# A change to a kernel

A Trainium2 kernel in raw Bass. Each change is traced through the code before it is run; then its result is given, and at the end why.

## The inputs

From the reference program:

~~~python
D_MODEL = 2048
BATCH = 1
SEQ = 512
DEPTH = 1
CHUNK = 64
N_MIXERS = 2
EPS = 1e-6
SSM_EXPAND = 2
D_INNER = SSM_EXPAND * D_MODEL
SSM_HEADDIM = 64
SSM_HEADS = D_INNER // SSM_HEADDIM
SSM_GROUPS = 8
SSM_HEADS_PER_GROUP = SSM_HEADS // SSM_GROUPS
SSM_STATE = 128
SSM_CONV = 4
SSD_CHUNK = CHUNK
CONV_DIM = D_INNER + 2 * SSM_GROUPS * SSM_STATE
SSM_IN = D_INNER + CONV_DIM + SSM_HEADS
DT_MIN = 1e-3
DT_MAX = 1e-1
POOL_EXPAND = 2
D_POOL = POOL_EXPAND * D_MODEL
POOL_WINDOWS = (2, 4, 8, 16)
POOL_GROUPS = len(POOL_WINDOWS)
POOL_GROUP_DIM = D_POOL // POOL_GROUPS
D_MIX = D_MODEL
D_RNN = D_MIX // 2
RNN_BLOCKS = 16
RNN_BLOCK = D_RNN // RNN_BLOCKS
CONV_WIDTH = 4
LRU_C = 8.0
MLA_HEADS = 8
QK_NOPE = 128
QK_ROPE = 64
V_HEAD = 128
D_ATT = MLA_HEADS * V_HEAD
Q_LORA = 512
KV_LORA = 512
ROPE_THETA = 10000.0
Q_BLOCK = 128
IN_SPLITS = (D_RNN, D_RNN, Q_LORA, KV_LORA, QK_ROPE, D_ATT)
D_IN = D_RNN + D_RNN + Q_LORA + KV_LORA + QK_ROPE + D_ATT
ADA_SCALE = 0.5
def setup_inputs(seed=0):
    out = dict(first_inputs(seed))
    for name, value in second_inputs(seed + 1).items():
        if name != "x":
            out[name + "_2"] = value
    return out
def setup_inputs(seed=0):
    import zlib
    import numpy as np
    out = dict(_drawn_inputs(seed))
    spreads = {}
    factors = {'ssm_conv_b': 5.634,
     'b_ada_2': 5.668,
     'conv_b_2': 8.0,
     'b_rg_a_2': 200.0,
     'b_rg_x_2': 64.0,
     'q_a_norm_2': 8.0,
     'w_uq_2': 3.723,
     'kv_a_norm_2': 8.0,
     'q_norm_nope_2': 8.0,
     'q_norm_rope_2': 8.0,
     'k_norm_nope_2': 8.0,
     'k_norm_rope_2': 8.0,
     'w_rg_a_2': 2.772}
    for name, (base, spread) in spreads.items():
        noise = np.random.default_rng([zlib.crc32(name.encode()), seed]).standard_normal(out[name].shape)
        drawn = base * np.exp(spread * noise) if base else spread * noise
        out[name] = __import__('jax').numpy.asarray(drawn.astype(out[name].dtype))
    for name, factor in factors.items():
        out[name] = (out[name] * factor).astype(out[name].dtype)
    return out
~~~

## The kernel

This version passes the check below. Parts that the changes do not touch are left out, as marked.

~~~python
from contextlib import ExitStack
import numpy as np
import concourse.bass as bass
from concourse import mybir
F32 = mybir.dt.float32
F32R = mybir.dt.float32r
I32 = mybir.dt.int32
ALU = mybir.AluOpType
ACT = mybir.ActivationFunctionType
AX_X = mybir.AxisListType.X
P = 128
SEQ = 512
NT = SEQ // P
# ... lines 14 to 45 left out
RNN_BLOCKS = 8
ATT_HEADS = 8
NOPE, ROPE, VH = 128, 64, 128
QH = NOPE + ROPE
PAIRS = ATT_HEADS // 2
# ... lines 51 to 71 left out
U_OUT2 = U_PAIR + PAIRS * 4
# ... lines 73 to 93 left out
def score_bank(p, k):
    return 4 + k % 2 if p == PAIRS - 1 else 2 + k % 3
def turn_bank(p, j):
    return 6 if p == PAIRS - 1 else 5 + j % 2
# ... lines 98 to 100 left out
    def done(self, instruction):
        instruction.then_inc(self.sem, 1)
        self.n += 1
# ... lines 104 to 114 left out
def build_program(nc, x, ln_g, final_g, ssm_w_in, ssm_conv_w, ssm_conv_b, ssm_dt_bias, ssm_a_log, ssm_d,
# ... lines 116 to 119 left out
    with ctx:
# ... lines 121 to 215 left out
        ga = sb("ga", [P, RNN_BLOCKS, SEQ], F32, scope2)
# ... lines 217 to 262 left out
        gth = sb("gth", [P, 2, SEQ], F32, scope_a)
        nrm, nri = (ysq[:, k * 24:(k + 1) * 24].rearrange("p (k t h) -> p k t h", k=3, t=NT) for k in range(2))
# ... lines 265 to 295 left out
        root_asked = sem("root_asked")
        root_done = sem("root_done")
# ... lines 298 to 422 left out
        ga_tanh_ready = sem("ga_tanh_ready")
# ... lines 424 to 450 left out
        def _(sp):
# ... lines 452 to 476 left out
            def body(g, prev, cur):
                if not cur:
                    return
                for u in range(GU):
# ... lines 481 to 488 left out
                    elif p == 3:
# ... lines 490 to 601 left out
            with sp.Fori(0, PAIRS) as i:
# ... lines 603 to 631 left out
        def _(pool):
# ... lines 633 to 717 left out
            for g in range(PAIRS):
# ... lines 719 to 733 left out
        def _(act):
# ... lines 735 to 740 left out
            nc.scalar.activation(th_c[:], ones[:, 0:KB], ACT.Sqrt)
            def x_std(t):
                act.wait_ge(dve_step, (1, 2, 4, 6)[t])
                nc.scalar.activation(xrs[:, t:t + 1], xrs[:, t:t + 1], ACT.Sqrt).then_inc(root_done, 1)
# ... lines 745 to 792 left out
            def conv_tap(g, j):
# ... lines 794 to 798 left out
                elif not first:
# ... lines 800 to 892 left out
            act.wait_ge(root_asked, 1)
            nc.scalar.activation(yrs, yrs, ACT.Sqrt).then_inc(root_done, 1)
# ... lines 895 to 934 left out
            act.wait_ge(root_asked, 2)
            for r in (x1rr, x1rs):
                nc.scalar.activation(r, r, ACT.Sqrt).then_inc(root_done, 1)
# ... lines 938 to 984 left out
            def panels(part, unit, count, dst, lru=None, first=0):
                with act.Fori(first, count) as i:
                    for u in range(UPP):
# ... lines 988 to 990 left out
                        if u == UPP - 1:
# ... lines 992 to 996 left out
                                                 ).then_inc(f_bank_freed, 1)
                            if lru is not None:
                                act.wait_ge(var_ready, i + (lru + 1))
                                nc.scalar.activation(lt[4][:], lt[4][:], ACT.Sqrt).then_inc(dev_ready, 1)
                        if part == 2 and first:
                            kr_hi(u)
                        else:
                            split_hi(i * UPP + (unit + RING + u), u, i + (landed_before(unit) + 2))
                        if lru is None:
                            continue
                        j = i + lru
                        if u == 1:
                            act.wait_ge(gates_summed, i + (lru + 1))
                            nc.scalar.activation(lt[1][:], ps[:, 4, :], ACT.Tanh, bias=lc[:, 5:6], scale=0.5)
                            nc.scalar.activation(lt[2][:], ps[:, 5, :], ACT.Tanh, bias=lc[:, 6:7], scale=0.5
                                                 ).then_inc(gates_free, 1)
                            nc.scalar.activation(lt[3][:], gr[:, bass.ds(j, 1), :].rearrange("p o n -> p (o n)"),
                                                 ACT.Tanh, scale=0.5).then_inc(gates_ready, 1)
                        if u == 2:
                            act.wait_ge(logs_ready, i + (lru + 1))
                            nc.scalar.activation(lt[0][:], lt[1][:], ACT.Exp)
                            nc.scalar.activation(lt[4][:], lt[4][:], ACT.Exp).then_inc(decays_ready, 1)
            panels(0, U_RNN, 4, xr, first=1)
            panels(1, U_RNN + 16, 4, gr)
            panels(2, U_QKV, 3, qkvc, 0)
            panels(2, U_QKV, 4, qkvc, 0, first=3)
            for u in range(RING):
                split_hi(U_GA + u, u, landed_before(U_GA) + 1)
                if u in (0, 2):
                    part = u // 2
                    if part:
                        act.wait_ge(latent_added, part)
                    else:
                        act.wait_ge(rnn_done, NT)
                        act.wait_ge(f_bank_freed, 2 * (RNN_PANELS + QKV_PANELS + 1))
                    nc.scalar.activation(gr[:, 0:LORA_KB, :], qkvc[:, part * LORA_KB:(part + 1) * LORA_KB, :], ACT.Square
                                         ).then_inc(latent_squared, 1)
            panels(3, U_GA, 3, ga, 4)
            act.wait_ge(root_asked, 3)
            nc.scalar.activation(small[:, 12:24], small[:, 12:24], ACT.Sqrt).then_inc(root_done, 1)
            panels(3, U_GA, 4, ga, 4, first=3)
            act.wait_ge(rnn_done, RNN_BLOCKS)
            for b in range(LORA_KB, 2 * LORA_KB):
                make_c_hi(b)
            act.wait_ge(gains_landed, 64)
            act.wait_ge(latent_rms_ready, 1)
            def read_tile(g, t):
                bank = tile_bank(g, t)
                if t % 4 < 3:
                    act.wait_ge(tile_done, g * 6 + t - t // 4 + 1)
                else:
                    act.wait_ge(unit_used, U_PAIR + g * 4 + t // 4 * 2 + 2)
                if t < 4:
                    if g and t == 0:
                        act.wait_ge(q_turned, g)
                        act.wait_ge(rope_turned, g)
                    acc = ps[:, bank, 0:2 * QH]
                    nc.scalar.activation(q_tok[:, t, :, :].rearrange("p h n -> p (h n)"), acc, ACT.Copy,
                                         scale=rsq[:, t:t + 1])
                    nc.scalar.activation(q_sq[:, t, :, :].rearrange("p h n -> p (h n)"), acc, ACT.Square,
                                         scale=rsq[:, t:t + 1]).then_inc(tile_read, 1)
                else:
                    r = rskv[:, t - 4:t - 3]
                    nc.scalar.activation(kv_tok[g % 2][:, t - 4, :, :].rearrange("p h n -> p (h n)"),
                                         ps[:, bank, :], ACT.Copy, scale=r)
                    keys = ps[:, bank, :].rearrange("p (h n) -> p h n", h=2)[:, :, 0:NOPE]
                    nc.scalar.activation(k_sq[:, t - 4, :, :], keys, ACT.Square, scale=r).then_inc(tile_read, 1)
            def pair_hi(n):
                split_hi(U_PAIR + n, n % RING, landed_before(U_PAIR) + 1 + n // RING)
            def make_y2_hi(b):
                src = xr[:, b, :] if b < RNN_BLOCKS else ga[:, b - RNN_BLOCKS, :]
                if b >= RNN_BLOCKS:
                    act.wait_ge(head_read, b - RNN_BLOCKS + 1)
# ... lines 1070 to 1083 stand in the diff
                    nc.scalar.activation(kt[:, h, :], ps[:, bank, :], ACT.Copy, scale=gain_c[:, 1:2]
                                         ).then_inc(qk_ready, 1)
                act.wait_ge(pe_turned, g + 2)
                nc.scalar.activation(qpt[:], ps[:, QPE_BANK, :], ACT.Copy).then_inc(qk_ready, 1)
                if g + 1 < PAIRS:
                    read_tile(g + 1, 2)
            def scores(p):
                g = p + 1
                cur = g < PAIRS
                for k in range(8):
# ... lines 1094 to 1099 stand in the diff
                    if p or k >= 4:
                        act.wait_ge(prob_turned, p * 8 + k - 3)
                    nc.scalar.activation(prob[k % 4][:, 0:n], ps[:, score_bank(p, k), 0:n], ACT.Exp,
                                         bias=sm[:, 1, k:k + 1], scale=nrs[:, qb, h:h + 1],
                                         accum_out=sm[:, 2, k:k + 1]).then_inc(exp_ready, 1)
                    if k == 0:
                        if p:
                            act.wait_ge(head_read, p * 2)
                        nc.scalar.activation(gth[:], ga[:, 2 * p:2 * p + 2, :], ACT.Tanh, scale=0.5
# ... lines 1109 to 1118 stand in the diff
                    if not cur and k in (2, 4, 6):
                        pair_hi(PAIRS * 4 + 3 + k // 2)
                if cur:
                    turned(g)
            for t in range(4):
                read_tile(0, t)
            for n in range(4, 6):
                pair_hi(n)
            for t in range(4, 8):
                read_tile(0, t)
            for n in range(6, 8):
                pair_hi(n)
            act.wait_ge(mask_ready, 1)
            nc.scalar.activation(ident_r[:], ident[:], ACT.Copy)
            nc.scalar.activation(mask_r[:], maskn[:], ACT.Copy).then_inc(mask_ready, 1)
            turned(0)
            for p in range(PAIRS):
                scores(p)
            pair_hi(PAIRS * 4 + 7)
            for b in range(KB - 2, KB):
                make_y2_hi(b)
            def out2_panel(i, last, first=0):
                for u in range(first, OUT2_UPP):
                    if not last or u < OUT2_UPP - RING:
                        split_hi(i * OUT2_UPP + (U_OUT2 + RING + u), u % RING,
                                 i * (OUT2_UPP // RING) + (landed_before(U_OUT2) + 2 + u // RING))
                if last:
                    for t in range(NT):
                        act.wait_ge(o_ready, i + t + 1)
                        act.dma_start(out_tok[:, t, i * TCOL:(i + 1) * TCOL], oo[:, t, :]).then_inc(out_stored, 16)
                    return
                act.wait_ge(o_ready, i + 1)
                act.dma_start(out_tok[:, :, bass.ds(i * TCOL, TCOL)], oo[:]).then_inc(out_stored, 16)
            out2_panel(0, False, RING)
            with act.Fori(1, OUT_PANELS - 1) as i:
                out2_panel(i, False)
            out2_panel(OUT_PANELS - 1, True)
            act.wait_ge(out_stored, 16 * (OUT_PANELS + NT))
        @block.vector
        def _(dve):
            st = Steps(dve, dve_step)
            def x_var(t):
                dve.wait_ge(xss_ready, t + 1)
                st.done(nc.vector.tensor_scalar(xrs[:, t:t + 1], xss[:, t:t + 1], 1.0 / D, EPS, ALU.mult, ALU.add))
            def x_scale(t):
                dve.wait_ge(root_done, t + 1)
                st.done(nc.vector.reciprocal(xrs[:, t:t + 1], xrs[:, t:t + 1]))
                st.wait()
                for n in range(NT if t == NT - 1 else 1):
                    size = TCOL if t == NT - 1 else D
                    at = slice(n * size, (n + 1) * size)
                    nc.vector.tensor_scalar(xt[:, t, at], xt[:, t, at], xrs[:, t:t + 1], None, ALU.mult
                                            ).then_inc(x_normed, 1)
            dve.wait_ge(cols_turned, 1)
            nc.vector.tensor_copy(cols[:, 0:P], ps[:, 7, 0:P]).then_inc(cols_ready, 1)
            x_var(0)
            for t in range(1, NT):
                x_var(t)
                x_scale(t - 1)
            x_scale(NT - 1)
            dve.wait_ge(cols_ready, 1)
            def conv_and_c():
                dve.wait_ge(cols_ready, 2)
                for k in range(TAPS + 1):
                    at = ROW_CONV_W[k] if k < TAPS else ROW_CONV_B
                    st.done(nc.vector.tensor_scalar(convc[:, k, :], cols[:, at:at + CONV_BLOCKS], 0.5, None,
                                                    ALU.mult))
                dve.wait_ge(c_tanh_ready, 1)
                st.done(nc.vector.scalar_tensor_tensor(silu_c[:], th_c[:], 1.0, cols[:, ROW_C:ROW_C + KB],
                                                       ALU.add, ALU.mult))
                st.wait()
                st.done(nc.vector.tensor_scalar(silu_c[:], silu_c[:], 0.5, None, ALU.mult))
                st.wait()
# ... lines 1192 to 1341 left out
            def chunk_collect(gp, c):
# ... lines 1343 to 1346 left out
                elif c < NQ - 1:
# ... lines 1348 to 1446 left out
            mean_eps(yrs, ps[:, 4, 0:NT], D_INNER, 4 * EPS).then_inc(root_asked, 1)
            dve.wait_ge(root_done, NT + 1)
# ... lines 1449 to 1517 left out
            nc.vector.scalar_tensor_tensor(x1rr, x1gs, 1.0 / D, x1rr, ALU.mult, ALU.add).then_inc(root_asked, 1)
            dve.wait_ge(root_done, NT + 2)
# ... lines 1520 to 1530 left out
            for kb in range(KB):
                if kb == 4:
                    dve.wait_ge(root_done, NT + 3)
# ... lines 1534 to 1707 left out
            dve.sem_inc(root_asked, 1)
            panels(U_GA, 3, 4, first=2)
            dve.wait_ge(root_done, NT + 4)
# ... lines 1711 to 1724 left out
                    last = nc.vector.tensor_tensor(d[..., ROPE // 2:ROPE], temps[2], temps[3], ALU.add)
                    if d is not dst[-1]:
                        st.done(last)
                return last
            dve.wait_ge(gains_landed, 64)
            st.done(nc.vector.tensor_tensor(kr_tok[:], kr_tok[:], krs.unsqueeze(2).broadcast_to([P, NT, ROPE]),
                                            ALU.mult))
            st.wait()
            st.done(nc.vector.tensor_tensor(kr_tok[:], kr_tok[:],
                                            gain_b[:, ROPE:].unsqueeze(1).broadcast_to([P, NT, ROPE]), ALU.mult))
            st.wait()
            rotate([qpe[:, :, 0, :], qpe[:, :, 1, :]], kr_tok[:]).then_inc(kpe_ready, 1)
            def pair_lo(n):
                split_lo(U_PAIR + n, n % RING)
            def q_sums(g):
                dve.wait_ge(tile_read, g * 8 + NT)
                st.done(nc.vector.tensor_reduce(nrm[:, 0, :, :], q_sq[:, :, :, 0:NOPE], AX_X, ALU.add))
                st.done(nc.vector.tensor_reduce(nrm[:, 1, :, :], q_sq[:, :, :, NOPE:], AX_X, ALU.add))
            def k_sums(g):
                dve.wait_ge(tile_read, g * 8 + 8)
                st.done(nc.vector.tensor_reduce(nrm[:, 2, :, :], k_sq[:], AX_X, ALU.add))
                st.wait()
                st.done(mean_eps(nrm[:, 0, :, :], nrm[:, 0, :, :], NOPE))
                st.done(mean_eps(nrm[:, 1, :, :], nrm[:, 1, :, :], ROPE))
                st.done(mean_eps(nrm[:, 2, :, :], nrm[:, 2, :, :], NOPE))
                st.wait()
                dve.sem_inc(root_asked, 1)
            def by_head(ap, n):
                return ap.rearrange("p t h -> p (t h)").unsqueeze(2).broadcast_to([P, 2 * NT, n])
            def norms(g):
                dve.wait_ge(root_done, g + (NT + 5))
                st.done(nc.vector.reciprocal(nri[:], nrm[:]))
                st.wait()
                st.done(nc.vector.tensor_scalar(nrs[:], nri[:, 0, :, :], SM_SCALE, None, ALU.mult))
                st.done(nc.vector.tensor_tensor(ratio[:], nrm[:, 0, :, :], nri[:, 1, :, :], ALU.mult))
                st.wait()
            def scale_k(g):
                v_ = kv_tok[g % 2][:, :, :, 0:NOPE].rearrange("p t h n -> p (t h) n")
                nc.vector.tensor_tensor(v_, v_, by_head(nri[:, 2, :, :], NOPE), ALU.mult).then_inc(kv_normed, 1)
            def scale_qpe(g):
                dve.wait_ge(rope_turned, g + 1)
                v_ = qpe[:].rearrange("p t h n -> p (t h) n")
                nc.vector.tensor_tensor(v_, v_, by_head(ratio[:], ROPE), ALU.mult).then_inc(qpe_scaled, 1)
            def row_max(p, k):
                h, qb = head_and_rows(k)
                n = (qb + 1) * P
                dve.wait_ge(scored, p * 8 + k + 1)
                st.done(nc.vector.tensor_reduce(sm[:, 0, k:k + 1], ps[:, score_bank(p, k), 0:n], AX_X, ALU.max))
                st.wait()
                nc.vector.tensor_scalar(sm[:, 1, k:k + 1], sm[:, 0, k:k + 1], nrs[:, qb, h:h + 1], -1.0,
                                        ALU.mult, ALU.mult).then_inc(max_ready, 1)
            def scale_prob(p, k):
                dve.wait_ge(exp_ready, p * 8 + k + 1)
                st.done(nc.vector.reciprocal(sm[:, 3, k:k + 1], sm[:, 2, k:k + 1]))
                st.wait()
                n = (head_and_rows(k)[1] + 1) * P
                nc.vector.tensor_scalar(prob[k % 4][:, 0:n], prob[k % 4][:, 0:n], sm[:, 3, k:k + 1], None, ALU.mult
                                        ).then_inc(prob_ready, 1)
            def keep_prob(p, j):
                h, qb = head_and_rows(j)
                dve.wait_ge(prob_turned, p * 8 + j + 1)
                nc.vector.tensor_copy(pt[h][:, 0:qb + 1, qb * P:(qb + 1) * P],
                                      ps[:, turn_bank(p, j), 0:(qb + 1) * P].rearrange("p (k q) -> p k q", q=P)
                                      ).then_inc(pt_ready, 1)
            def head_out(p, h):
                dve.wait_ge(head_summed, p * 2 + h + 1)
                nc.vector.scalar_tensor_tensor(ga[:, p * 2 + h, :], ps[:, 7, :], 0.5, gth[:, h, :], ALU.mult, ALU.mult
                                               ).then_inc(head_read, 1)
            def make_y2_lo(b):
                src = xr[:, b, :] if b < RNN_BLOCKS else ga[:, b - RNN_BLOCKS, :]
                dve.wait_ge(y2_hi_ready, b + 1)
                nc.vector.tensor_tensor(y2_block(b, 1), src, y2_block(b, 0).bitcast(F32), ALU.subtract
                                        ).then_inc(y2_lo_ready, 1)
# ... lines 1798 to 1842 stand in the diff
                else:
                    pair_lo(PAIRS * 4 + 7)
                head_out(p, 1)
            q_sums(0)
            for n in range(4, 6):
                pair_lo(n)
            dve.wait_ge(kpe_turned, 1)
            nc.vector.tensor_copy(kpt[:], ps[:, 5, :]).then_inc(kpt_ready, 1)
            k_sums(0)
            for n in range(6, 8):
                pair_lo(n)
            norms(0)
            scale_k(0)
            scale_qpe(0)
            for p in range(PAIRS):
                scores(p)
            dve.sem_inc(z_bank_freed, NT)
            for b in range(KB - 2, KB):
                make_y2_lo(b)
            dve.sem_inc(out_stored, 16)
            def out2_panel(i, last, first=0):
                for u in range(first, OUT2_UPP):
                    if u == OUT2_UPP - 1:
                        dve.wait_ge(xo_landed, i * 16 + 16)
                        dve.wait_ge(out_stored, i * 16 + 16)
                        for t in range(NT):
                            if t < NT - 1:
                                dve.wait_ge(z_bank_done, i * (NT - 1) + t + 1)
                            else:
                                dve.wait_ge(unit_used, i * OUT2_UPP + (U_OUT2 + OUT2_UPP))
                            nc.vector.tensor_tensor(oo[:, t, :], ps[:, t, :], gateb[:, bass.ds(i * TCOL, TCOL)],
                                                    ALU.mult).then_inc(z_bank_freed, 1)
                            dve.wait_ge(z_bank_freed, i * NT + (NT + t + 1))
                            ins = nc.vector.scalar_tensor_tensor(oo[:, t, :], xo[:, t, :], x1rs[:, t:t + 1],
                                                                 oo[:, t, :], ALU.mult, ALU.add)
                            if last or t == NT - 1:
                                ins.then_inc(o_ready, 1)
                        if not last:
                            dve.wait_ge(o_ready, i + 1)
                            dve.sem_inc(xo_free, 1)
                    if not last or u < OUT2_UPP - RING:
                        split_lo(i * OUT2_UPP + (U_OUT2 + RING + u), u % RING)
            out2_panel(0, False, RING)
            with dve.Fori(1, OUT_PANELS - 1) as i:
                out2_panel(i, False)
            out2_panel(OUT_PANELS - 1, True)
        @block.tensor
        def _(pe):
            pe.wait_ge(consts_made, 1)
            def turn_x(t, kb):
                return nc.tensor.transpose(ps[:, 2 + kb % X_BANKS, t * P:(t + 1) * P],
                                           xt[:, t, kb * P:(kb + 1) * P], ident[:])
            def turn_block(kb):
                if kb >= X_BANKS:
                    pe.wait_ge(hn_lo_ready, kb - X_BANKS + 1)
                pe.wait_ge(x_normed, NT + kb // (KB // NT))
                for t in range(NT):
                    mm = turn_x(t, kb)
                mm.then_inc(x_turned, 1)
            pe.wait_ge(gain_rows_landed, GAIN_ROWS * 16)
            nc.tensor.transpose(ps[:, 7, 0:P], vrows[:, 0, :], ident[:]).then_inc(cols_turned, 1)
            for t in range(NT - 1):
                pe.wait_ge(x_normed, t + 1)
                for kb in range(X_EARLY):
                    turn_x(t, kb)
            for kb in range(X_EARLY):
                pe.wait_ge(x_normed, NT + kb // (KB // NT))
                turn_x(NT - 1, kb).then_inc(x_turned, 1)
            def turn_rows():
                pe.wait_ge(small_landed, SMALL * 16)
                pe.wait_ge(hn_lo_ready, 5)
                for t in range(1, 4):
# ... lines 1915 to 1952 left out
            def project(g, u):
                p, kq = divmod(u, UPP)
                s = u % RING
                if kq == 0:
# ... lines 1957 to 1959 left out
                    elif p == 0 and later:
                        pe.wait_ge(x_acc_freed, g * 3)
                    elif p == 1 and later:
                        pe.wait_ge(z_acc_freed, g * 2 - 1)
                    elif p == 4 and later:
# ... lines 1965 to 2171 left out
            def tile(g, t):
                q = t < 4
                if t % 4 == 0:
                    pe.wait_ge(lo_ready, U_PAIR + g * 4 + (2 if q else 4))
                    if g == 0:
                        pe.wait_ge(c_lo_ready, LORA_KB if q else 2 * LORA_KB)
                if g:
                    pe.wait_ge(tile_read, g * 8 + t - 1)
                elif t == 1:
                    pe.wait_ge(gates_free, RNN_BLOCKS + 1)
                elif t == 4:
                    pe.wait_ge(f_bank_freed, 34)
                    pe.wait_ge(latent_rms_ready, 1)
                n = 2 * QH if q else TCOL
                bank = tile_bank(g, t)
                at = slice(t % 4 * P, (t % 4 + 1) * P)
                for k in range(LORA_KB):
                    slot = k // TKT + (0 if q else 2)
                    w = [r[:, slot, k % TKT * n:(k % TKT + 1) * n] for r in (w_hi, w_lo)]
                    kb = k if q else LORA_KB + k
                    mm = three(ps[:, bank, 0:n], c_hi[:, kb, at], c_lo[:, kb, at], *w, k == 0, k == LORA_KB - 1)
                if t % 4 < 3:
                    mm.then_inc(tile_done, 1)
                else:
                    mm.then_inc(unit_used, 2)
            def score(p, j):
                if j == 0:
                    pe.wait_ge(qk_ready, 5 * p + 5)
                behind = 2 if p == PAIRS - 1 else 3
                n = (j + 1) * P
                at = slice(j * P, n)
                banks = [score_bank(p, 2 * j + h) for h in range(2)]
                for h, bank in enumerate(banks):
                    if 2 * j + h >= behind:
                        pe.wait_ge(exp_ready, p * 8 + 2 * j + h - behind + 1)
                    nc.tensor.matmul(ps[:, bank, 0:n], qt[:, h, at], kt[:, h, 0:n], start=True, stop=False)
                    nc.tensor.matmul(ps[:, bank, j * P:n], ident_r[:], mask_r[:], start=False, stop=False)
                for h, bank in enumerate(banks):
                    rows = slice(h * ROPE, (h + 1) * ROPE)
                    nc.tensor.matmul(ps[:, bank, 0:n], qpt[rows, at], kpt[rows, 0:n], start=False, stop=True
                                     ).then_inc(scored, 1)
            def turn_prob(p, j):
                qb = head_and_rows(j)[1]
                pe.wait_ge(prob_ready, p * 8 + j + 1)
                kept = p * 8 + j - (0 if p == PAIRS - 1 else 1)
                if kept > 0:
                    pe.wait_ge(pt_ready, kept)
                for kb in range(qb + 1):
                    mm = nc.tensor.transpose(ps[:, turn_bank(p, j), kb * P:(kb + 1) * P],
                                             prob[j % 4][:, kb * P:(kb + 1) * P], ident[:])
                mm.then_inc(prob_turned, 1)
            def head_sum(p, h):
                pe.wait_ge(pt_ready, p * 8 + h + 7)
                if p or h:
                    pe.wait_ge(head_read, p * 2 + h)
                for kb in range(NT):
                    mm = nc.tensor.matmul(ps[:, 7, kb * P:], kv_tok[p % 2][:, kb, h, NOPE:], pt[h][:, kb, kb * P:],
                                          start=kb == 0, stop=kb == NT - 1)
                mm.then_inc(head_summed, 1)
            def turn_q_tok(g):
                pe.wait_ge(tile_read, g * 8 + NT)
                if g:
                    pe.wait_ge(exp_ready, g * 8 - 1)
                for h, bank in enumerate(Q_BANKS):
                    for t in range(NT):
                        mm = nc.tensor.transpose(ps[:, bank, t * P:(t + 1) * P], q_tok[:, t, h, 0:NOPE], ident[:])
                mm.then_inc(q_turned, 1)
            def turn_k_tok(g):
                pe.wait_ge(kv_normed, g + 1)
                if g:
                    pe.wait_ge(exp_ready, g * 8)
                pe.wait_ge(qk_ready, 5 * g + 1)
                for h, bank in enumerate(K_BANKS):
                    for t in range(NT):
                        mm = nc.tensor.transpose(ps[:, bank, t * P:(t + 1) * P], kv_tok[g % 2][:, t, h, 0:NOPE],
                                                 ident[:])
                mm.then_inc(k_turned, 1)
            def turn_qpe(g):
                pe.wait_ge(qpe_scaled, g + 1)
                pe.wait_ge(qk_ready, 5 * g + 2)
                for t in range(NT):
                    mm = nc.tensor.transpose(ps[:, QPE_BANK, t * P:(t + 1) * P],
                                             qpe[:, t, :, :].rearrange("p h n -> p (h n)"), ident[:])
                mm.then_inc(pe_turned, 1)
            out2_at = iter([(u, t) for u in range(RING) for t in range(NT)])
            def out2_tiles(count):
                for _ in range(count):
                    u, t = next(out2_at)
                    if t == 0:
                        pe.wait_ge(lo_ready, U_OUT2 + u + 1)
                        pe.wait_ge(y2_lo_ready, (u + 1) * TKT)
                    if u == 0 and t == 0:
                        pe.wait_ge(tile_read, PAIRS * 8)
                    at = slice(t * P, (t + 1) * P)
                    for k in range(TKT):
                        w = [r[:, u, k * TCOL:(k + 1) * TCOL] for r in (w_hi, w_lo)]
                        b = u * TKT + k
                        mm = three(ps[:, t, :], y2_block(b, 0)[:, at], y2_block(b, 1)[:, at], *w, b == 0, False)
                    if t == NT - 1:
                        mm.then_inc(unit_used, 1)
# ... lines 2272 to 2305 stand in the diff
                else:
                    out2_tiles(1)
                head_sum(p, 1)
                if cur:
                    turn_rest(g)
            def turn_rest(g):
                turn_k_tok(g)
                turn_qpe(g)
                if g + 1 < PAIRS:
                    tile(g + 1, 2)
            for t in range(8):
                tile(0, t)
            turn_kpe()
            turn_q_tok(0)
            tile(1, 0)
            tile(1, 1)
            pe.wait_ge(kpt_ready, 1)
            pe.wait_ge(mask_ready, 2)
            turn_rest(0)
            for p in range(PAIRS):
                scores(p)
            def out2_unit(i, u):
                pe.wait_ge(y2_lo_ready, (u + 1) * TKT)
                tok_unit(i * OUT2_UPP + (U_OUT2 + u + 1), u % RING, TCOL,
                         [lambda b: y2_block(b, 0), lambda b: y2_block(b, 1)], u * TKT,
                         u == 0, u == OUT2_UPP - 1,
                         lambda t: pe.wait_ge(z_bank_freed, i * NT + t + 1), z_bank_done)
            for u in range(RING, OUT2_UPP):
                out2_unit(0, u)
            with pe.Fori(1, OUT_PANELS) as i:
                for u in range(OUT2_UPP):
                    out2_unit(i, u)
_INS = ["x", "ln_g", "final_g", "ssm_w_in", "ssm_conv_w", "ssm_conv_b", "ssm_dt_bias", "ssm_a_log", "ssm_d",
        "ssm_norm_g", "ssm_w_out", "c_2", "positions_2", "w_ada_2", "b_ada_2", "w_in_2", "conv_w_2", "conv_b_2",
        "w_rg_a_2", "b_rg_a_2", "w_rg_x_2", "b_rg_x_2", "lru_lambda_2", "q_a_norm_2", "w_uq_2", "kv_a_norm_2",
        "w_ukv_2", "q_norm_nope_2", "q_norm_rope_2", "k_norm_nope_2", "k_norm_rope_2", "w_out_2"]
def kernel(**inputs):
    import concourse.bacc as _bacc
    from concourse.bass_utils import run_bass_kernel_spmd as _run
    nc = _bacc.Bacc("TRN2", target_bir_lowering=False, num_devices=1)
    arrays = {f"in_{name}_dram": np.ascontiguousarray(inputs[name]) for name in _INS}
    steps = np.arange(0, ROPE, 2, dtype=np.float32) / np.float32(ROPE)
    arrays["in_inv_freq_dram"] = (np.float32(1.0) / np.power(np.float32(10000.0), steps)).astype(np.float32)
    args = [nc.dram_tensor(name, a.shape, mybir.dt.from_np(a.dtype), kind="ExternalInput").ap()
            for name, a in arrays.items()]
    out = nc.dram_tensor("out_0_dram", (1, SEQ, D), F32, kind="ExternalOutput").ap()
    build_program(nc, *args, out)
    r = _run(nc, [arrays], core_ids=[0])
    return r.results[0]["out_0_dram"]
~~~

## The check

Each version is built for the chip and then run in the instruction-level simulator with its race detector on. The run must end, and the outputs must be finite and agree with the reference within bounds. A version can fail by a data race, a semaphore race, a deadlock, NaN or inf, wrong values, a read of memory that it has not written, or a refusal by the build. The simulator fills memory that was never written with NaN and refuses most reads of bytes that still belong to an earlier tile.

## Change 1, to the kernel above

~~~diff
--- before.py
+++ after.py
@@ -1070,14 +1070,15 @@
                     act.wait_ge(y2_lo_ready, b - RNN_BLOCKS + 1)
                 nc.scalar.activation(y2_block(b, 0), src, ACT.Copy).then_inc(y2_hi_ready, 1)
             def turned(g):
-                act.wait_ge(root_asked, g + 4)
-                nc.scalar.activation(nrm[:], nrm[:], ACT.Sqrt).then_inc(root_done, 1)
                 act.wait_ge(q_turned, g + 1)
                 for h, bank in enumerate(Q_BANKS):
                     nc.scalar.activation(qt[:, h, :], ps[:, bank, :], ACT.Copy, scale=gain_c[:, 0:1]
                                          ).then_inc(qk_ready, 1)
                 if g + 1 < PAIRS:
                     read_tile(g + 1, 0)
+                act.wait_ge(root_asked, g + 4)
+                nc.scalar.activation(nrm[:], nrm[:], ACT.Sqrt).then_inc(root_done, 1)
+                if g + 1 < PAIRS:
                     read_tile(g + 1, 1)
                 act.wait_ge(k_turned, g + 1)
                 for h, bank in enumerate(K_BANKS):
@@ -1094,6 +1095,8 @@
                     if cur and k in (2, 4, 6):
                         for t in range(k + 1, min(k + 3, 8)):
                             read_tile(g, t)
+                    if cur and k == 6:
+                        pair_hi(g * 4 + 6)
                     h, qb = head_and_rows(k)
                     n = (qb + 1) * P
                     act.wait_ge(max_ready, p * 8 + k + 1)
@@ -1109,10 +1112,11 @@
                                              ).then_inc(ga_tanh_ready, 1)
                     if cur and k in (2, 3):
                         pair_hi(g * 4 + 2 + k)
-                    if cur and k in (6, 7):
-                        pair_hi(g * 4 + k)
+                    if cur and k == 7:
+                        pair_hi(g * 4 + 7)
                         if g + 1 == PAIRS:
-                            make_y2_hi(k - 6)
+                            make_y2_hi(0)
+                            make_y2_hi(1)
                     if not cur and k < 6:
                         for b in range(2 * k + 2, 2 * k + 4):
                             make_y2_hi(b)
@@ -1798,45 +1802,65 @@
             def scores(p):
                 g = p + 1
                 cur = g < PAIRS
-                for k in range(8):
-                    if k == 6:
-                        keep_prob(p, 1)
-                    row_max(p, k)
-                    if k >= 1:
-                        scale_prob(p, k - 1)
-                    if k in (5, 7):
-                        keep_prob(p, k - 5)
-                    if k == 1:
-                        dve.wait_ge(ga_tanh_ready, p + 1)
-                        st.done(nc.vector.scalar_tensor_tensor(gth[:], gth[:], 1.0, ga[:, 2 * p:2 * p + 2, :],
-                                                               ALU.add, ALU.mult))
-                    if cur and k == 2:
-                        q_sums(g)
-                    if cur and k in (3, 4):
-                        pair_lo(g * 4 + 1 + k)
-                    if cur and k == 6:
-                        k_sums(g)
-                    if cur and k == 7:
-                        pair_lo(g * 4 + 6)
-                        if g + 1 == PAIRS:
-                            make_y2_lo(0)
-                    if not cur and k < 6:
-                        for b in range(2 * k + 2, 2 * k + 4):
-                            make_y2_lo(b)
-                    if not cur and k in (3, 5, 7):
-                        pair_lo(PAIRS * 4 + 2 + (k + 1) // 2)
+                row_max(p, 0)
+                row_max(p, 1)
+                scale_prob(p, 0)
+                dve.wait_ge(ga_tanh_ready, p + 1)
+                st.done(nc.vector.scalar_tensor_tensor(gth[:], gth[:], 1.0, ga[:, 2 * p:2 * p + 2, :],
+                                                       ALU.add, ALU.mult))
+                scale_prob(p, 1)
+                if not cur:
+                    for b in range(2, 6):
+                        make_y2_lo(b)
+                row_max(p, 2)
+                row_max(p, 3)
+                scale_prob(p, 2)
+                if cur:
+                    q_sums(g)
+                else:
+                    make_y2_lo(6)
+                    make_y2_lo(7)
+                scale_prob(p, 3)
+                keep_prob(p, 0)
+                if cur:
+                    pair_lo(g * 4 + 4)
+                else:
+                    pair_lo(PAIRS * 4 + 4)
+                keep_prob(p, 1)
+                if cur:
+                    pair_lo(g * 4 + 5)
+                else:
+                    make_y2_lo(8)
+                    make_y2_lo(9)
+                row_max(p, 4)
+                row_max(p, 5)
+                scale_prob(p, 4)
+                keep_prob(p, 2)
+                scale_prob(p, 5)
                 keep_prob(p, 3)
+                if not cur:
+                    pair_lo(PAIRS * 4 + 5)
+                    for b in range(10, 14):
+                        make_y2_lo(b)
+                row_max(p, 6)
+                row_max(p, 7)
+                keep_prob(p, 4)
+                scale_prob(p, 6)
+                keep_prob(p, 5)
                 scale_prob(p, 7)
-                keep_prob(p, 4)
-                keep_prob(p, 5)
-                if g + 1 == PAIRS:
-                    make_y2_lo(1)
+                if not cur:
+                    pair_lo(PAIRS * 4 + 6)
                 keep_prob(p, 6)
+                keep_prob(p, 7)
+                if cur:
+                    k_sums(g)
+                    pair_lo(g * 4 + 6)
+                    if g + 1 == PAIRS:
+                        make_y2_lo(0)
+                        make_y2_lo(1)
+                head_out(p, 0)
                 if cur:
                     norms(g)
-                keep_prob(p, 7)
-                head_out(p, 0)
-                if cur:
                     scale_k(g)
                     scale_qpe(g)
                     pair_lo(g * 4 + 7)
@@ -2272,34 +2296,51 @@
             def scores(p):
                 g = p + 1
                 cur = g < PAIRS
-                for j in range(NT):
-                    if cur and j in (1, 2):
-                        tile(g, 2 * j + 2)
-                    score(p, j)
-                    if not cur:
-                        out2_tiles(2)
-                    if cur and j < 2:
-                        tile(g, 2 * j + 3)
-                    if j >= 2:
-                        turn_prob(p, 2 * j - 4)
-                    if cur and j == 2:
-                        tile(g, 7)
-                    if not cur:
-                        out2_tiles(1)
-                    if j >= 2:
-                        turn_prob(p, 2 * j - 3)
+                score(p, 0)
+                if cur:
+                    tile(g, 3)
+                    tile(g, 4)
+                else:
+                    out2_tiles(3)
+                score(p, 1)
+                if cur:
+                    tile(g, 5)
+                else:
+                    out2_tiles(2)
+                turn_prob(p, 0)
+                if not cur:
+                    out2_tiles(1)
+                turn_prob(p, 1)
+                if cur:
+                    tile(g, 6)
+                else:
+                    out2_tiles(1)
+                score(p, 2)
+                turn_prob(p, 2)
+                if not cur:
+                    out2_tiles(1)
+                turn_prob(p, 3)
+                if cur:
+                    tile(g, 7)
+                else:
+                    out2_tiles(1)
+                score(p, 3)
                 turn_prob(p, 4)
                 if not cur:
                     out2_tiles(1)
                 turn_prob(p, 5)
+                if g + 1 < PAIRS:
+                    tile(g + 1, 0)
+                else:
+                    out2_tiles(1)
                 if cur:
                     turn_q_tok(g)
                 turn_prob(p, 6)
-                if g + 1 < PAIRS:
-                    tile(g + 1, 0)
-                elif cur:
+                if not cur:
                     out2_tiles(1)
                 turn_prob(p, 7)
+                if not cur:
+                    out2_tiles(1)
                 head_sum(p, 0)
                 if g + 1 < PAIRS:
                     tile(g + 1, 1)
~~~

### Trace

1. The diff, hunk by hunk.
   - ACT `turned(g)`: the `root_asked` wait and the `Sqrt` of `nrm` move below the two `qt` copies and `read_tile(g+1, 0)`. Touches `nrm`, `q_tok`, `q_sq`, `root_done`.
   - ACT `scores`, k = 6: `pair_hi(g*4+6)` moves above Exp 6, directly behind `read_tile(g, 7)`.
   - ACT `scores`, k = 7: `pair_hi(g*4+7)`, then `make_y2_hi(0)` and `(1)` together when `g + 1 == PAIRS`.
   - DVE `scores(p)`: unrolled and reordered. Touches `sm`, `prob`, `pt`, `gth`, `nrm`, `nrs`, `max_ready`, `prob_ready`, `pt_ready`, `lo_ready`, `y2_lo_ready`.
   - PE `scores(p)`: unrolled. `turn_prob` 0 and 1 go before score 2. `tile(g+1, 0)` or `out2_tiles(1)` goes before `turn_q_tok(g)`. Touches the score, turn and tile banks.

2. Hunk 1: does `read_tile(g+1, 0)` overwrite `q_sq[:, 0]` while `q_sums(g)` reads it, now that `root_asked` no longer stands in front?
   - For g = 0, `read_tile(1, 0)` waits `tile_done` 7. `tile(1, 0)` waits `lo_ready` U_PAIR+6, which comes from `pair_lo(5)`, issued on DVE after `q_sums(0)`. The Trainium skill describes VectorE's queue as strict FIFO, but that is not a completion fence. The kernel itself leans on one increment covering earlier instructions of an engine: `q_tok` is published by the increment on `q_sq`. So this order is of a kind already used.
   - For g ≥ 1, ACT has passed `max_ready` p*8+8. `row_max(p, 7)` calls `st.wait()` after the `st.done` of `q_sums(g)`, so those reads are complete.
   - `q_tok[:, 0]` is held by the `q_turned` and `rope_turned` waits in `read_tile`. The Pool code behind `rope_turned` is left out.

3. `nrm` and `nrs`. `norms(g)` waits `root_done` g+NT+5, and the count order of `root_done` is unchanged (after the latent root at NT+4). `norms(g)` rewrites `nrs` after `scale_prob(p, 7)`, which waited `exp_ready` p*8+8, so the last Exp that takes `nrs` as scale is finished. That closes it.

4. `pair_hi(g*4+6)` rewrites slot 2 of `w_hi`. `read_tile(g, 7)` comes just before it and waits `unit_used` U_PAIR+g*4+4, the increment on `tile(g, 7)`, the last reader of slots 2 and 3. Safe.

5. First trip, p = 0, g = 1, across the three engines.
   - PE runs score 0, tile 3 (`tile_read` 10, from `turned(0)`), tile 4 (`tile_read` 11), then score 1 (k = 3 waits `exp_ready` 1). Tile 5 waits `tile_read` 12, from `read_tile(1, 3)` at ACT k = 2.
   - DVE publishes `prob_ready` 1 and 2, so `turn_prob` 0 and 1 go. `scale_prob(3)` needs Exp 3, which has no `prob_turned` wait at p = 0. `keep_prob` 0 and 1 follow.
   - Tile 6 waits `tile_read` 13, then score 2 waits `exp_ready` 2 and 3. `turn_prob(2)` needs `pt_ready` 1 and `turn_prob(3)` needs `pt_ready` 2; both are published before `row_max(4)`.
   - ACT k = 4 reads tiles 5 and 6, both issued on PE before score 2. Tile 7 waits `tile_read` 14, which is tile 5 read. Score 3 waits `exp_ready` 4 and 5.
   - `turn_prob(4)` needs `pt_ready` 3 and `turn_prob(5)` needs 4, from `keep_prob` 2 and 3. Each is earlier on DVE than `keep_prob(4)`.
   - `tile(2, 0)` waits `lo_ready` U_PAIR+10 (`pair_lo` 8 and 9, already issued) and `tile_read` 15 (tile 6). Then `turn_q_tok(1)` waits `exp_ready` 7. No circle appears.

6. Middle trip, p = 1. `score(1, 0)` waits `qk_ready` 10. Exp 0 waits `prob_turned` 5, already met. The remaining order equals step 5 with offsets of 8, so this trip also passes. Tile and Q/K bank numbers are left out, so bank overlap cannot be confirmed for `tile(g+1, 0)`; its wait `tile_read` g*8+7 protects the tile two back.

7. `out2_at` budget: RING × NT entries. With RING 4 (its definition is not printed; slots 0–3 are used as `n % RING`) that is 16. At p = 2 there is one in the new else branch and one before `head_sum(p, 1)`. At p = 3 there are 3 + 2, eight singles after turns 0 to 7, and one before `head_sum(p, 1)`, making 14. The total of 16 matches, and the iterator does not run dry.

8. Trip p = 2, g = 3: `g + 1 < PAIRS` is 4 < 4, false, so PE takes `out2_tiles(1)` straight after `turn_prob(p, 5)` and before `turn_q_tok(3)`, `turn_prob(2, 6)` and `turn_prob(2, 7)`. It is the first draw, u = 0, t = 0. Its waits:
   - `lo_ready` U_OUT2+1, from `pair_lo(16)`, issued early on DVE: met.
   - `y2_lo_ready` ≥ TKT, which needs `make_y2_lo(0)` at least.
   - `tile_read` 32, from `read_tile(3, 7)`: met by ACT k = 6.

   Who supplies `y2_lo_ready` in time?

9. New DVE order at p = 2: `scale_prob(7)`, `keep_prob(p, 6)`, `keep_prob(p, 7)`, `k_sums(3)`, `pair_lo(18)`, then `make_y2_lo(0)`, `make_y2_lo(1)`. `keep_prob(2, 6)` starts with `dve.wait_ge(prob_turned, 2*8 + 7)`, that is 23.
   - After `turn_prob(2, 5)`, `prob_turned` stands at 22. The 23rd increment is on `turn_prob(2, 6)`, which is behind `out2_tiles(1)` in the PE stream.
   - So PE waits for `y2_lo_ready`, which DVE gives only after `keep_prob` 6 and 7. DVE waits for `prob_turned` 23, which PE gives only after that wait.

10. Does another increment break the circle? The only printed increment of `y2_lo_ready` is in `make_y2_lo`, and no earlier call exists in p ≤ 2. ACT cannot help: it only makes `y2_hi`. Before the change, PE drew its tile after `turn_prob(6)`. DVE called `make_y2_lo(0)` at k = 7 and `make_y2_lo(1)` before `keep_prob(p, 6)`, so both sides were free. The change moved both ends of this dependency in opposite directions.

11. The last trip, p = 3, is never reached. Its `make_y2_lo` calls 2 to 5 stand before `row_max(2)`, with `y2_hi` made at ACT k = 0 and 1, which looks consistent.

12. Weighing. The nearest earlier risk is `q_sq` in step 2, closed by `lo_ready` for g = 0 and `max_ready` later. The circle in steps 8 to 10 holds on every schedule, because each wait sits in program order on its own engine. The forecast is that trips 0 and 1 complete, then PE and DVE stop at p = 2, with ACT next blocked at `q_turned` 4.

Verdict before the run: it deadlocks (chance of passing: 3 in 100).

### Result

The version deadlocked.

~~~text
DeadlockException: Deadlock detected!
simulate(): machine quiescent with 18 timeline(s) still parked — deadlock:
  core 0 I-10126: parked on SemWait { wait: SyncWait { sync_type: semaphore, id: 244, ant_name: Some("y2_lo_ready"), wait_mode: sem_ge_imm, wait_value: Some(2), wait_reg: None }, receive_overhead_ns: 12 }
  core 0 I-10724: parked on SemWait { wait: SyncWait { sync_type: semaphore, id: 96, ant_name: Some("barrier_Pool_Activation_PE_DVE_SP_gather"), wait_mode: sem_ge_imm, wait_value: Some(4), wait_reg: None }, receive_overhead_ns: 8 }
  core 0 I-2652: parked on SemWait { wait: SyncWait { sync_type: semaphore, id: 227, ant_name: Some("q_turned"), wait_mode: sem_ge_imm, wait_value: Some(4), wait_reg: None }, receive_overhead_ns: 8 }
  core 0 I-5048: parked on SemWait { wait: SyncWait { sync_type: semaphore, id: 238, ant_name: Some("prob_turned"), wait_mode: sem_ge_imm, wait_value: Some(23), wait_reg: None }, receive_overhead_ns: 7 }
[cut]
~~~

## Trying a fix

Steps 8 to 10 found this fault: `y2_lo_ready` 2 is PE's wait, `prob_turned` 23 DVE's; `q_turned` 4 is ACT behind PE; the listing is cut. The p = 2 draw must follow `turn_prob(p, 7)`; moving it there keeps DVE's new order, including `k_sums` before `make_y2_lo`.

~~~diff
--- before.py
+++ after.py
@@ -2332,5 +2332,5 @@
                 if g + 1 < PAIRS:
                     tile(g + 1, 0)
-                else:
+                elif not cur:
                     out2_tiles(1)
                 if cur:
@@ -2340,5 +2340,5 @@
                     out2_tiles(1)
                 turn_prob(p, 7)
-                if not cur:
+                if g + 1 >= PAIRS:
                     out2_tiles(1)
                 head_sum(p, 0)
~~~

With turns 6 and 7 issued first, DVE can pass both `keep_prob` calls and publish `y2_lo_ready` 2. Draws stay at 2 for p = 2 and 14 for p = 3, so `out2_at` still yields 16. The p = 3 waits, counted through turn 7, close no circle. What remains is the last trip, never run so far: a hidden race over slots or left-out staging code could show there. Chance of passing: 87 in 100.

The patched version passed the check.

The pass bears out the forecast: trips p = 2 and p = 3 now run to the end. It tests both edits together and was not run on a chip. The patch cures the fault, since PE issues turns 6 and 7 before it waits. It gives up only the p = 2 draw's early place. "must follow `turn_prob(p, 7)`" holds only while DVE's new order stays; by the printed waits, both `make_y2_lo` calls placed before `keep_prob(p, 6)` would also do.

## Why change 1 failed

The deciding rule: a wait blocks its own engine's stream, so two waits whose only increments lie behind each other never end. Before the change, DVE's place for both `make_y2_lo` calls, ahead of `keep_prob(p, 6)`, kept them clear of turns 6 and 7. A chip would hang too, since the circle consists of semaphore waits in program order; not run there.

The trace in hindsight. The forecast was right, and steps 8 to 10 decided it. Step 10 names both moves, but by the printed order DVE's alone closes a circle: a draw left after turn 6 would still stand before turn 7, which `keep_prob(p, 7)` needs. The first result confirms the three forecast stops and shows that TKT is 2. The recount of `out2_tiles` draws, 2 + 14 = 16, agrees with the code, and the patched version keeps it. Steps 4 and 7 took RING as 4, though its definition is not printed; step 6 left the bank numbers open, and step 2 the Pool code and, unsaid, the body of `st.wait()`. The patched version's pass raised no error there but prints none of those lines.

To carry over. When a reordering moves a consumer earlier on one engine or its producer later on another, list for each trip, those that take a special branch included, which waits stand before the producer. Check that none of them is fed, directly or through another engine, only from behind the consumer's wait. Moving the consumer back requires the same check against every wait that now stands before the producer, here those of `keep_prob(p, 6)`, `keep_prob(p, 7)` and the later ones up to `make_y2_lo`'s own.
